# A change to a kernel

A Trainium2 kernel in Tile for eight cores. Each change is traced through the code before it is run; then its result is given, and at the end why.

## The inputs

From the reference program:

~~~python
D_MODEL = 1024
BATCH = 1
SEQ = 512
DEPTH = 1
CONV_WIDTH = D_MODEL // 2
CONV_KERNEL = 31
N_HEADS = 8
HEAD_DIM = 64
ATT_WIDTH = N_HEADS * HEAD_DIM
N_BRANCH = 2
D_FF = -(-8 * D_MODEL // (3 * 256)) * 256
IN_COLS = 2 * CONV_WIDTH + 3 * ATT_WIDTH + N_BRANCH * D_MODEL
Q_BLOCK = 128
EPS = 1e-6
FOX_HEADS = 8
FOX_WIDTH = FOX_HEADS * HEAD_DIM
DIFF_HEADS = 4
DIFF_QK_DIM = 64
DIFF_V_DIM = 2 * DIFF_QK_DIM
DIFF_WIDTH = DIFF_HEADS * DIFF_V_DIM
MIX_WIDTH = FOX_WIDTH + DIFF_WIDTH
D_FF_2 = ((8 * D_MODEL + 767) // 768) * 256
BLOCK_Q = 128
NEG_INF = -1e30
SPLIT_SIZES = (
    FOX_WIDTH,
    FOX_WIDTH,
    FOX_WIDTH,
    FOX_HEADS,
    2 * DIFF_HEADS * DIFF_QK_DIM,
    2 * DIFF_HEADS * DIFF_QK_DIM,
    DIFF_WIDTH,
)
IN_WIDTH = sum(SPLIT_SIZES)
_drawn_inputs = setup_float32
def setup_float32(seed=0):
    out = dict(first_inputs(seed))
    for name, value in second_inputs(seed + 1).items():
        if name != "x":
            out[name + "_2"] = value
    return out
def setup_float32(seed=0):
    import zlib
    import numpy as np
    out = dict(_drawn_inputs(seed))
    spreads = {}
    factors = {'pre_mix_g': 4.247,
     'post_mix_g': 4.002,
     'pre_ffn_g': 4.256,
     'post_ffn_g': 5.415,
     'conv_b': 4.513,
     'conv_ln_g': 7.31,
     'conv_ln_b': 7.859,
     'mix_norm_g_2': 4.346,
     'lambda_q1_2': 200.0,
     'lambda_k1_2': 4.554,
     'lambda_q2_2': 84.72,
     'lambda_k2_2': 23.272,
     'diff_norm_g_2': 24.225,
     'ffn_norm_g_2': 5.349,
     'final_norm_g_2': 23.182}
    for name, (base, spread) in spreads.items():
        noise = np.random.default_rng([zlib.crc32(name.encode()), seed]).standard_normal(out[name].shape)
        drawn = base * np.exp(spread * noise) if base else spread * noise
        out[name] = __import__('jax').numpy.asarray(drawn.astype(out[name].dtype))
    for name, factor in factors.items():
        out[name] = (out[name] * factor).astype(out[name].dtype)
    return out
def setup_inputs():
    return {k: jnp.asarray(v).astype(jnp.bfloat16) for k, v in setup_float32(0).items()}
~~~

## The kernel

This version passes the check below.

~~~python
import contextlib
import ml_dtypes
import numpy as np
from concourse import bass, mybir
from concourse.libnrt import PhysicalAddress, get_dma_mask_from_physical, logical_to_physical_core_id
BF = mybir.dt.bfloat16
H = mybir.dt.float16
F32 = mybir.dt.float32
A = mybir.ActivationFunctionType
OP = mybir.AluOpType
AX = mybir.AxisListType
G = [list(range(8))]
ALL = ("core_a", "core_b", "hbm")
EPS = 1e-6
NEG = -1e30
def input_shard_spec():
    return {
        "ada_w": (None, ALL, None),
        "c": (None, ALL),
        "conv_w": (None, None, ALL),
        "conv_b": (None, ALL),
        "w_ffn_out": (None, ALL, None),
        "b_forget_2": (None, ALL),
        "w_gate_2": (None, None, ALL),
        "w_up_2": (None, None, ALL),
        "w_down_2": (None, ALL, None),
    }
I32 = mybir.dt.int32
ET = mybir.EngineType
def _consts():
    b = ml_dtypes.bfloat16
    i = np.arange(128)
    up = lambda m: m.astype(np.float32)
    ident = np.eye(128, dtype=np.float32)
    ones = np.ones((128, 128), np.float32)
    negtri = -up(i[:, None] >= i[None, :])
    mask_s = np.where(i[:, None] >= i[None, :], NEG, 0.0)
    mask_q = np.where(i[None, :] > i[:, None], NEG, 0.0)
    id2 = 0.5 * up((i[:, None] % 64) == np.arange(64)[None, :])
    tri = up(i[:, None] <= i[None, :])
    cb = np.concatenate([negtri, -ones, mask_s, mask_q, tri, id2], 1).astype(b)
    t = np.arange(512, dtype=np.float64)
    kd = np.zeros((8, 2, 512), np.float16)
    for r in range(8):
        v = t * 2.0 ** (-2.0 * (r // 2 + 1))
        hi = v.astype(np.float16)
        kd[r, 0] = hi
        kd[r, 1] = v - hi.astype(np.float64)
    return ident.astype(b), cb, kd
def kernel(tc, ins, outs):
    nc = tc.nc
    out = outs[0]
    pid = nc.partition_id()
    id_np, cb_np, kd_np = _consts()
    id_d = nc.inline_tensor(id_np, name="c_id")
    cb_d = nc.inline_tensor(cb_np, name="c_cb")
    kd_d = nc.inline_tensor(kd_np, name="c_kd")
    order = {ET.PE, ET.Activation, ET.DVE, ET.Pool, ET.SP}
    with (
        tc.sbuf_pool(name="sb", bufs=1) as sb,
        tc.psum_pool(name="ps", bufs=8) as pp,
        contextlib.ExitStack() as region,
    ):
        region.enter_context(tc.manual_schedule(engines=order))
        V_, S_, P_, T_ = nc.vector, nc.scalar, nc.gpsimd, nc.tensor
        def T(name, shape, dt=BF, tag=None, bufs=1):
            return sb.tile(shape, dt, name=name, tag=tag or name, bufs=bufs)
        def bank(dt=F32):
            return pp.tile([128, 512 if dt == F32 else 1024], dt, tag="b", name="bank")
        def exch(pairs, **kw):
            with tc.collective(replica_groups=G, shared_outs=[o for o, _ in pairs], sems=len(pairs)) as cc:
                inc = [
                    cc.remote_dma_broadcast_einops(o, i, remote_sem=q, **kw) for q, (o, i) in zip(cc.sems, pairs)
                ]
                last = cc.last_trigger
                for q, n, (o, _) in zip(cc.sems, inc, pairs):
                    cc.wait_inc(q, n, acquire=[o])
            return last
        def held(dma, trigger):
            tc.add_manual_dep(
                dma.ins, trigger.ins.name,
                mybir.DependencyInfo(mybir.DependencyClass.Sync, mybir.DependencyReason.DATA), reason="send first",
            )
        def lnexp():
            S_.preload_act_table_set("natural_log_exp_and_others")
        crow = T("crow", [1, 128])
        nc.sync.dma_start(out=crow[:], in_=ins["c"][0:1, :])
        ada = T("ada", [128, 6144], tag="ada")
        S_.dma_start(out=ada[:, 0:2048], in_=ins["ada_w"][0, :, 0:2048])
        vecA = T("vecA", [64, 128])
        vecB = T("vecB", [64, 128])
        vo = {}
        def load_vecs(eng, tile, col, items):
            r0 = 0
            for name, rows in items:
                src = ins[name]
                d = tile[r0:r0 + rows, :]
                if name == "final_norm_g_2":
                    v = src[:].rearrange("(r c) -> r c", c=128)
                elif name in ("conv_ln_g", "conv_ln_b"):
                    v = src[0, :].rearrange("(r a p) -> a r p", r=8, a=4)
                    d = d.rearrange("a (r p) -> a r p", r=8)
                else:
                    v = src[0, :].rearrange("(r c) -> r c", c=128)
                eng.dma_start(out=d, in_=v)
                vo[name] = col + r0
                r0 += rows
        V_.memset(vecA[:], 0.0)
        load_vecs(nc.sync, vecA, 0, [("ada_b", 48), ("pre_mix_g", 8)])
        ident = T("ident", [128, 128])
        nc.sync.dma_start(out=ident[:], in_=id_d[:, :])
        xt = T("xt", [128, 4, 1024], tag="wo")
        xsrc = ins["x"][0].rearrange("(i p) d -> p i d", p=128)
        for i in range(4):
            (nc.sync if i % 2 else S_).dma_start(out=xt[:, i, :], in_=xsrc[:, i, :])
        w1 = T("w1", [128, 8, 320], tag="w1")
        w_in = ins["w_in"][0]
        src = w_in[:, 0:2560].rearrange("(k p) (j c) -> p k j c", p=128, j=5)
        for k in range(8):
            nc.sync.dma_start(
                out=w1[:, k, :].rearrange("p (j c) -> p j c", j=5), in_=src[:, k, :, bass.ds(pid * 64, 64)]
            )
        cwr = T("cwr", [33, 2, 64])
        P_.memset(cwr[:], 0.0)
        P_.memset(vecB[:], 0.0)
        for n, lo, hi in (("conv_w", 0, 31), ("conv_b", 32, 33)):
            src = ins[n][0] if n == "conv_w" else ins[n][0:1, :]
            P_.dma_start(out=cwr[lo:hi, :, :], in_=src.unsqueeze(1).to_broadcast([hi - lo, 2, 64]))
        load_vecs(P_, vecB, 64, [
            ("post_mix_g", 8), ("pre_ffn_g", 8), ("post_ffn_g", 8), ("mix_norm_g_2", 8), ("ffn_norm_g_2", 8),
            ("conv_ln_g", 4), ("conv_ln_b", 4), ("diff_norm_g_2", 1), ("final_norm_g_2", 8),
        ])
        wg1 = T("wg1", [128, 8, 256])
        cb = T("cb", [128, 704])
        nc.sync.dma_start(out=cb[:], in_=cb_d[:, :])
        for k in range(2):
            nc.sync.dma_start(
                out=wg1[:, 4 * k:4 * k + 4, :],
                in_=w_in[512 * k:512 * k + 512, 2560:4608].rearrange("(k p) c -> p k c", p=128)[
                    :, :, bass.ds(pid * 256, 256)
                ],
            )
        negtri, negones, mask_s, mask_q, tri = [cb[:, 128 * j:128 * j + 128] for j in range(5)]
        id2 = cb[:, 640:704]
        xs_tok = T("xs_tok", [64, 1024])
        nc.sync.dma_start(out=xs_tok[:], in_=ins["x"][0, bass.ds(pid * 64, 64), :])
        def rows(dst, src):
            for h in range(2):
                nc.sync.dma_start(out=dst[:, 512 * h:512 * h + 512], in_=src[:, 512 * h:512 * h + 512])
        wco = T("wco", [128, 4, 1024])
        wao = T("wao", [128, 4, 1024])
        for t, n in ((wco, "w_conv_out"), (wao, "w_att_out")):
            for a in range(4):
                nc.sync.dma_start(
                    out=t[:, a, :], in_=ins[n][0].rearrange("(r a p) c -> a r p c", r=8, a=4)[a]
                )
        for j in range(4):
            lo = 2048 + 1024 * j
            nc.sync.dma_start(out=ada[:, lo:lo + 1024], in_=ins["ada_w"][0, :, lo:lo + 1024])
        wo = T("wo", [128, 8, 1024], tag="wo")
        def load_wo(ks):
            return [nc.sync.dma_start(out=wo[:, k, :], in_=ins["w_o"][0, 128 * k:128 * k + 128, :]) for k in ks]
        load_wo(range(4))
        o1024 = T("o1024", [128, 128])
        o512 = T("o512", [128, 128])
        o128 = T("o128", [128, 128])
        ones = T("ones", [128, 128])
        zer = T("zer", [128, 512])
        V_.memset(zer[:], 0.0)
        V_.memset(ones[:], 1.0)
        epst = T("epst", [128, 1], F32)
        def warm(n, p=None):
            p = bank() if p is None else p
            for _ in range(n):
                T_.matmul(p[:], lhsT=zer[:, 0:128], rhs=zer[:], start=True, stop=True)
        warm(5)
        V_.memset(epst[:], EPS)
        V_.memset(o1024[:], 1.0 / 1024)
        V_.memset(o512[:], 1.0 / 512)
        V_.memset(o128[:], 1.0 / 128)
        lnexp()
        def rsqrt(dst, src, scale=1.0, bias=None):
            p = dst.shape[0]
            tmp = T("lnt", [128, 256], F32)
            t = tmp[0:p, 0:dst.shape[1]]
            S_.activation(out=t, in_=src, func=A.Ln, scale=scale, bias=epst[0:p, :] if bias is None else bias)
            S_.activation(out=dst, in_=t, func=A.Exp, scale=-0.5)
        U = T("U", [128, 560], H)
        P_.memset(U[:], 0.0)
        idh = T("idh", [128, 128], H)
        vT = T("vT", [128, 128], F32)
        pc_ = bank()
        T_.matmul(pc_[:, 0:1], lhsT=crow[:], rhs=ones[0:1, 0:1], start=True, stop=True)
        warm(4)
        def V(name, n):
            return vT[:, vo[name]:vo[name] + n]
        ce = T("ce", [128, 2], F32)
        cact = T("cact", [128, 2])
        V_.tensor_scalar(out=ce[:, 0:1], in0=pc_[:, 0:1], scalar1=-1.0, scalar2=80.0, op0=OP.mult, op1=OP.min)
        S_.activation(out=ce[:, 0:1], in_=ce[:, 0:1], func=A.Exp)
        V_.tensor_scalar(out=ce[:, 0:1], in0=ce[:, 0:1], scalar1=1.0, scalar2=None, op0=OP.add)
        V_.reciprocal(ce[:, 0:1], ce[:, 0:1])
        V_.tensor_tensor(out=ce[:, 1:2], in0=ce[:, 0:1], in1=pc_[:, 0:1], op=OP.mult)
        V_.tensor_copy(cact[:, 0:1], ce[:, 1:2])
        V_.tensor_tensor(out=cact[:, 1:2], in0=ce[:, 1:2], in1=cact[:, 0:1], op=OP.subtract)
        modp = T("modp", [128, 48], F32)
        modr = [T("modr0", [128, 8, 16], F32), T("modr1", [128, 8, 32], F32)]
        mod = T("mod", [128, 48], F32)
        def ada_mm(n, lo, hi):
            p = bank()
            for m in range(lo, hi):
                T_.matmul(p[:, 2 * m:2 * m + 2], lhsT=ada[:, m * 128:(m + 1) * 128], rhs=cact[:], start=True, stop=True)
            return p
        def ada_send(n, lo, hi, p):
            V_.tensor_reduce(
                out=modp[:, lo:hi], in_=p[:, 2 * lo:2 * hi].rearrange("p (f t) -> p f t", t=2), axis=AX.X, op=OP.add
            )
            exch([(modr[n][:], modp[:, lo:hi])], repeat="R p f -> S p R f")
        def ada_fin(n, lo, hi):
            V_.tensor_reduce(
                out=mod[:, lo:hi], in_=modr[n][:].rearrange("p r f -> p f r"), axis=AX.X, op=OP.add
            )
            V_.tensor_tensor(out=mod[:, lo:hi], in0=mod[:, lo:hi], in1=V("ada_b", 48)[:, lo:hi], op=OP.add)
        sh1, sc1, ga1, sh2, sc2, ga2 = [mod[:, 8 * j:8 * j + 8] for j in range(6)]
        ss = T("ss", [128, 4, 2], F32)
        st = T("st", [128, 4], F32)
        rs = T("rs", [128, 4], F32)
        junk = T("junk", [128, 1024], tag="snd", bufs=4)
        dg = [T("dg%d" % i, [128, 128], H) for i in range(4)]
        def x_stat(i):
            S_.activation(out=junk[:, 0:512], in_=xt[:, i, 0:512], func=A.Square, accum_out=ss[:, i, 0:1])
            V_.tensor_tensor_reduce(
                out=junk[:, 512:1024], in0=xt[:, i, 512:1024], in1=xt[:, i, 512:1024], scale=1.0, scalar=0.0,
                op0=OP.mult, op1=OP.add, accum_out=ss[:, i, 1:2],
            )
            V_.tensor_tensor(out=st[:, i:i + 1], in0=ss[:, i, 0:1], in1=ss[:, i, 1:2], op=OP.add)
        def x_fin(i):
            rsqrt(rs[:, i:i + 1], st[:, i:i + 1], scale=1.0 / 1024)
            V_.tensor_scalar(out=dg[i][:], in0=idh[:], scalar1=rs[:, i:i + 1], scalar2=None, op0=OP.mult)
            for ft in range(8):
                T_.matmul(
                    px[ft][:, i * 128:(i + 1) * 128], lhsT=xt[:, i, ft * 128:(ft + 1) * 128], rhs=dg[i][:],
                    start=True, stop=True,
                )
        x_stat(0)
        ada_send(0, 0, 16, ada_mm(0, 0, 16))
        warm(4)
        pva = bank(BF)
        T_.transpose(pva[:, 64:128], vecA[:], ident[0:64, 0:64])
        V_.tensor_copy(vT[:, 0:64], pva[:, 64:128])
        px = [bank() for _ in range(8)]
        x_stat(1)
        V_.tensor_copy(idh[:], ident[:])
        warm(5, px[7])
        x_fin(0)
        x_stat(2)
        x_fin(1)
        x_stat(3)
        ada_fin(0, 0, 16)
        x_fin(2)
        x_fin(3)
        g1 = T("g1", [128, 8], F32)
        V_.scalar_tensor_tensor(out=g1[:], in0=sc1, scalar=1.0, in1=V("pre_mix_g", 8), op0=OP.add, op1=OP.mult)
        hT = T("hT", [128, 8, 512], H, tag="h8", bufs=3)
        for ft in range(8):
            if ft % 2:
                S_.activation(
                    out=hT[:, ft, :], in_=px[ft][:], func=A.Identity, scale=g1[:, ft:ft + 1], bias=sh1[:, ft:ft + 1]
                )
            else:
                V_.tensor_scalar(
                    out=hT[:, ft, :], in0=px[ft][:], scalar1=g1[:, ft:ft + 1], scalar2=sh1[:, ft:ft + 1],
                    op0=OP.mult, op1=OP.add,
                )
        S_.preload_act_table_set("exp_and_others")
        pu, pqk = bank(), bank()
        cwT = T("cwT", [128, 34], F32)
        pcw = bank(BF)
        T_.transpose(pcw[:, 0:33], cwr[:].rearrange("p a b -> p (a b)"), ident[0:33, 0:33])
        V_.tensor_copy(cwT[:, 0:33], pcw[:, 0:33])
        wdg = T("wdg", [128, 8, 2, 64])
        P_.memset(wdg[64:128, 7, 1, :], 0.0)
        for h in range(2):
            for g in range(2):
                n = 8 - (h and g)
                P_.tensor_tensor(
                    out=wdg[64 * h:64 * h + 64, 0:n, g, :],
                    in0=id2[64 * h:64 * h + 64, :].unsqueeze(1).to_broadcast([64, n, 64]),
                    in1=cwT[64 * h:64 * h + 64, 16 * g + h:16 * g + h + 2 * n - 1:2].unsqueeze(2).to_broadcast(
                        [64, n, 64]
                    ),
                    op=OP.mult,
                )
        for k in range(8):
            for p, lo in ((pu, 0), (pqk, 128)):
                T_.matmul(p[:], lhsT=w1[:, k, lo:lo + 128], rhs=hT[:, k, :], start=(k == 0), stop=(k == 7))
        qT = T("qT", [64, 512], H)
        kT = T("kT", [64, 512], H)
        sg = T("sg", [64, 512], H)
        V_.tensor_copy(kT[:], pqk[64:128, :])
        S_.activation(out=sg[:], in_=pu[64:128, :], func=A.Tanh, scale=0.5)
        S_.activation(out=qT[:], in_=pqk[0:64, :], func=A.Copy, scale=0.125)
        S_.preload_act_table(A.Softplus)
        V_.scalar_tensor_tensor(out=U[0:64, 30:542], in0=sg[:], scalar=1.0, in1=pu[0:64, :], op0=OP.add, op1=OP.mult)
        V_.tensor_copy(U[64:128, 29:541], U[0:64, 30:542])
        pvv = bank()
        for j in range(4):
            for k in range(8):
                T_.matmul(
                    pvv[:, j * 64:(j + 1) * 64], lhsT=hT[:, k, j * 128:(j + 1) * 128], rhs=w1[:, k, 256:320],
                    start=(k == 0), stop=(k == 7),
                )
        zb = [None] * 4
        sp = [T("sp%d" % j, [128, 512], tag="sp", bufs=8) for j in range(4)]
        at = [T("at%d" % j, [128, 512], H, tag="sp", bufs=8) for j in range(4)]
        spl = [T("spl%d" % j, [128, 512], tag="rc", bufs=4) for j in range(4)]
        for j in (3, 2, 1, 0):
            zb[j] = bank()
            c0 = 128 * j
            T_.matmul(zb[j][:, c0:512], lhsT=kT[:, c0:c0 + 128], rhs=qT[:, c0:512], start=True, stop=False)
            T_.matmul(zb[j][:, c0:c0 + 128], lhsT=ident[:], rhs=mask_s, start=False, stop=True)
            sf32 = T("sf%d" % j, [128, 512], F32, tag="snd", bufs=4)
            S_.activation(out=sf32[:, c0:512], in_=zb[j][:, c0:512], func=A.Softplus)
            V_.tensor_copy(sp[j][:, c0:512], sf32[:, c0:512])
            V_.tensor_tensor(out=spl[j][:, c0:512], in0=sf32[:, c0:512], in1=sp[j][:, c0:512], op=OP.subtract)
        S_.preload_act_table_set("exp_and_others")
        pc, pc2 = bank(), pvv
        for m in range(8):
            lw = wdg[:, m, :, :].rearrange("p a b -> p (a b)")
            T_.matmul(pc[:], lhsT=lw, rhs=U[:, 2 * m:2 * m + 512], start=(m == 0), stop=(m == 7))
            T_.matmul(pc2[:, 256:272], lhsT=lw, rhs=U[:, 2 * m + 512:2 * m + 528], start=(m == 0), stop=(m == 7))
        vv = T("vv", [128, 4, 64], H)
        V_.tensor_copy(vv[:].rearrange("p a b -> p (a b)"), pvv[:, 0:256])
        su_ = T("su_", [64, 8, 64], H)
        cvb = T("cvb", [64, 512], F32, tag="snd", bufs=4)
        S_.activation(out=cvb[:, 0:496], in_=pc[64:128, 16:512], func=A.Identity, bias=cwT[64:128, 32:33])
        S_.activation(out=cvb[:, 496:512], in_=pc2[64:128, 256:272], func=A.Identity, bias=cwT[64:128, 32:33])
        V_.tensor_tensor(
            out=su_[:].rearrange("p s t -> p (s t)"), in0=pc[0:64, :], in1=cvb[:], op=OP.add
        )
        ru = T("ru", [128, 4, 64], H)
        tr = exch([(ru[:], su_[:])], rearrange="R (a p) S f -> S (R p) a f", sizes={"a": 4})
        held(load_wo(range(4, 8))[0], tr)
        pxs = bank(BF)
        T_.transpose(pxs[:, 512:576], vecB[:], ident[0:64, 0:64])
        for ft in range(8):
            T_.transpose(pxs[:, ft * 64:ft * 64 + 64], xs_tok[:, ft * 128:(ft + 1) * 128], ident[0:64, 0:64])
        V_.tensor_copy(vT[:, 64:128], pxs[:, 512:576])
        hl = T("hl", [128, 8], F32)
        V_.tensor_scalar(out=hl[:, 0:8], in0=vT[:, vo["conv_ln_g"]:vo["conv_ln_g"] + 8], scalar1=0.5, scalar2=None, op0=OP.mult)
        def mean_of(p, src, w, nk):
            for k in range(nk):
                T_.matmul(p, lhsT=w[:], rhs=src[:, k, :], start=(k == 0), stop=(k == nk - 1))
        for j in (3, 2, 1, 0):
            for i in range(3, j - 1, -1):
                for l, h in enumerate((spl, sp)):
                    T_.matmul(
                        zb[j][:, 128 * i:512], lhsT=negtri if i == j else negones, rhs=h[i][:, 128 * i:512],
                        start=False, stop=(i == j and l == 1), skip_group_check=True,
                    )
            S_.activation(out=at[j][:, 128 * j:512], in_=zb[j][:, 128 * j:512], func=A.Exp)
        sgate = [T("sgate%d" % j, [128, 8, 64], H) for j in range(2)]
        rgate = [T("rgate%d" % j, [128, 8, 64], H) for j in range(2)]
        def gate_mm(p, j, ks):
            for k in ks:
                T_.matmul(
                    p[:], lhsT=wg1[:, k, j * 128:(j + 1) * 128], rhs=hT[:, k, :], start=(k == 0), stop=(k == 7)
                )
        def gate_out(p, j):
            S_.activation(out=sgate[j][:], in_=p[:].rearrange("p (s t) -> p s t", s=8), func=A.Tanh, scale=0.5)
        pg0, pg1 = bank(), bank()
        pm = bank()
        mean_of(pm[:, 0:64], ru, o512, 4)
        uc = T("uc", [128, 4, 64], F32)
        V_.tensor_tensor(
            out=uc[:], in0=ru[:], in1=pm[:, 0:64].unsqueeze(1).to_broadcast([128, 4, 64]), op=OP.subtract
        )
        usq = T("usq", [128, 4, 64])
        S_.activation(out=usq[:], in_=uc[:], func=A.Square)
        gate_mm(pg0, 0, range(4))
        pm2 = pm
        mean_of(pm2[:, 64:128], usq, o512, 4)
        nx = T("nx", [128, 64], F32)
        ny = T("ny", [128, 64], I32)
        nt = T("nt", [128, 64], F32)
        nyf = ny[:].bitcast(F32)
        V_.tensor_scalar(out=nx[:], in0=pm2[:, 64:128], scalar1=EPS, scalar2=None, op0=OP.add)
        V_.tensor_scalar(
            out=ny[:], in0=nx[:].bitcast(I32), scalar1=-0.5, scalar2=1597463007.0, op0=OP.mult, op1=OP.add
        )
        for _ in range(2):
            V_.tensor_tensor(out=nt[:], in0=nyf, in1=nyf, op=OP.mult)
            V_.scalar_tensor_tensor(out=nt[:], in0=nt[:], scalar=-0.5, in1=nx[:], op0=OP.mult, op1=OP.mult)
            V_.scalar_tensor_tensor(out=nyf, in0=nt[:], scalar=1.5, in1=nyf, op0=OP.add, op1=OP.mult)
        V_.tensor_tensor(out=uc[:], in0=uc[:], in1=nyf.unsqueeze(1).to_broadcast([128, 4, 64]), op=OP.mult)
        po = bank()
        for j in range(4):
            T_.matmul(
                po[0:64, 128 * j:512], lhsT=vv[:, j, :], rhs=at[j][:, 128 * j:512], start=(j == 0), stop=(j == 3)
            )
        so = T("so", [64, 8, 64], H)
        S_.activation(out=so[:].rearrange("p s t -> p (s t)"), in_=po[0:64, :], func=A.Copy)
        ro = T("ro", [128, 4, 64], H)
        exch([(ro[:], so[:])], rearrange="R (a p) S f -> S (R p) a f", sizes={"a": 4})
        xs = T("xs", [128, 8, 64], F32)
        S_.activation(out=xs[:].rearrange("p a b -> p (a b)"), in_=pxs[:, 0:512], func=A.Copy)
        gate_mm(pg0, 0, range(4, 8))
        gate_out(pg0, 0)
        wh = T("wh", [128, 4, 64], F32)
        th = T("th", [128, 4, 64], F32)
        us = T("us", [128, 4, 64], H)
        for a in range(4):
            V_.tensor_scalar(
                out=wh[:, a, :], in0=uc[:, a, :], scalar1=hl[:, a:a + 1], scalar2=hl[:, 4 + a:5 + a],
                op0=OP.mult, op1=OP.add,
            )
            S_.activation(
                out=th[:, a, :], in_=uc[:, a, :], func=A.Tanh, scale=hl[:, a:a + 1], bias=hl[:, 4 + a:5 + a]
            )
        gate_mm(pg1, 1, range(8))
        gate_out(pg1, 1)
        tr = exch(
            [(rgate[j][:], sgate[j][:]) for j in range(2)],
            rearrange="R P S F -> S P R F",
        )
        wf = T("wf", [128, 8, 2, 352])
        fsrc = ins["w_ffn_in"][0].rearrange("(k p) (j c) -> p k j c", p=128, j=2)
        for k in range(8):
            d = nc.sync.dma_start(out=wf[:, k, :, :], in_=fsrc[:, k, :, bass.ds(pid * 352, 352)])
            if k == 0:
                held(d, tr)
        wd = T("wd", [128, 3, 1024], tag="wd")
        for m, q in enumerate((128, 128, 96)):
            rows(wd[0:q, m, :], ins["w_ffn_out"][0, 128 * m:128 * m + q, :])
        lnexp()
        V_.scalar_tensor_tensor(out=us[:], in0=th[:], scalar=1.0, in1=wh[:], op0=OP.add, op1=OP.mult)
        def shard_mm(ps, w, src, nk):
            for m in range(8):
                w0 = 64 * (m % (8 // len(ps)))
                for k in range(nk):
                    T_.matmul(
                        ps[m * len(ps) // 8][:, w0:w0 + 64], lhsT=w[:, k, m * 128:(m + 1) * 128], rhs=src(k),
                        start=(k == 0), stop=(k == nk - 1),
                    )
        pcv, pa = bank(), bank()
        shard_mm([pa], wao, lambda k: ro[:, k, :], 4)
        shard_mm([pcv], wco, lambda k: us[:, k, :], 4)
        pad = ada_mm(1, 16, 48)
        m1 = T("m1", [128, 8, 64], H, tag="snd", bufs=4)
        m2 = T("m2", [128, 8, 64], H, tag="snd", bufs=4)
        mg = T("mg", [128, 8, 64], H)
        v3 = lambda p: p[:].rearrange("p (m t) -> p m t", m=8)
        pj = lambda p, j: p[:].rearrange("p (r j t) -> p r j t", r=4, j=2)[:, :, j, :]
        for m, r0, p in ((m1, 4, pa), (m2, 0, pcv)):
            for j in range(2):
                g = rgate[j][:, r0:r0 + 4]
                V_.scalar_tensor_tensor(
                    out=m[:, j:8:2, :], in0=g, scalar=1.0, in1=pj(p, j), op0=OP.add, op1=OP.mult
                )
        V_.tensor_tensor(out=mg[:], in0=m1[:], in1=m2[:], op=OP.add)
        ada_send(1, 16, 48, pad)
        py = [bank(), bank()]
        shard_mm(py, wo, lambda k: mg[:, k, :], 8)
        ada_fin(1, 16, 48)
        gg1 = T("gg1", [128, 8], F32)
        V_.scalar_tensor_tensor(out=gg1[:], in0=ga1, scalar=0.5, in1=V("post_mix_g", 8), op0=OP.mult, op1=OP.mult)
        gg2 = T("gg2", [128, 8], F32)
        V_.tensor_tensor(out=gg2[:], in0=ga2, in1=V("post_ffn_g", 8), op=OP.mult)
        g2 = T("g2", [128, 8], F32)
        V_.scalar_tensor_tensor(out=g2[:], in0=sc2, scalar=1.0, in1=V("pre_ffn_g", 8), op0=OP.add, op1=OP.mult)
        sh2h = T("sh2h", [128, 8], H)
        V_.tensor_copy(sh2h[:], sh2)
        cnt = [0]
        sent = []
        HALF = (slice(0, 4), slice(4, 8))
        def yv(ps, h):
            return ps[h][:, 0:256].rearrange("p (m t) -> p m t", m=4)
        def rstd_of(parts, half=1.0, w0=7):
            cnt[0] += 1
            n = cnt[0]
            sq = T("sq%d" % n, [128, 8, 64], tag="sq", bufs=2)
            for src, z in zip(parts, HALF):
                S_.activation(out=sq[:, z, :], in_=src, func=A.Square, scale=half)
            p = bank()
            warm(1)
            mean_of(p[:, 0:64], sq, o1024, 8)
            warm(w0)
            r = T("rr%d" % n, [128, 64], H, tag="rr", bufs=2)
            rsqrt(r[:], p[:, 0:64])
            return r[:].unsqueeze(1)
        def bc(v):
            return v.unsqueeze(2).to_broadcast([128, v.shape[1], 64])
        def residual(ps, gg, xin, name, half=1.0):
            xo = T(name, [128, 8, 64], F32, tag="xres", bufs=4)
            if gg is None:
                for h, z in enumerate(HALF):
                    V_.tensor_tensor(out=xo[:, z, :], in0=yv(ps, h), in1=xin[:, z, :], op=OP.add)
                return xo
            yg = T(name + "g", [128, 8, 64], H, tag="yg")
            r = rstd_of([yv(ps, 0), yv(ps, 1)], half)
            for h, z in enumerate(HALF):
                V_.tensor_tensor(out=yg[:, z, :], in0=yv(ps, h), in1=bc(gg[:, z]), op=OP.mult)
            for z in HALF:
                V_.tensor_tensor(out=yg[:, z, :], in0=yg[:, z, :], in1=r.to_broadcast([128, 4, 64]), op=OP.mult)
                V_.tensor_tensor(out=xo[:, z, :], in0=yg[:, z, :], in1=xin[:, z, :], op=OP.add)
            return xo
        def norm_gather(xin, g, name, sh=None):
            cuts = ((0, 2), (2, 4), (4, 8))
            hs = [T(name + "h%d" % q, [128, hi - lo, 64], H, tag="hsh%d" % q, bufs=2) for q, (lo, hi) in enumerate(cuts)]
            ha = T(name, [128, 8, 512], H, tag="h8", bufs=3)
            xg = T(name + "x", [128, 8, 64], H, tag="yg")
            r = rstd_of([xin[:, z, :] for z in HALF], 1.0, 9)
            for z in HALF:
                V_.tensor_tensor(out=xg[:, z, :], in0=xin[:, z, :], in1=bc(g[:, z]), op=OP.mult)
            for q, (lo, hi) in enumerate(cuts):
                V_.tensor_tensor(
                    out=hs[q][:], in0=xg[:, lo:hi, :], in1=r.to_broadcast([128, hi - lo, 64]), op=OP.mult
                )
                if sh is not None:
                    V_.tensor_tensor(out=hs[q][:], in0=hs[q][:], in1=bc(sh[:, lo:hi]), op=OP.add)
            sent[:] = [exch([(ha[:, lo:hi, :], hs[q][:]) for q, (lo, hi) in enumerate(cuts)], repeat="R p k t -> S p k (R t)")]
            return ha
        MS = (128, 128, 96)
        def ffn(ha, wi, wdn, name):
            pg = [bank() for _ in range(6)]
            def up(m, j, k):
                T_.matmul(
                    pg[2 * m + j][0:MS[m], :], lhsT=wi[:, k, j, 128 * m:128 * m + MS[m]], rhs=ha[:, k, :],
                    start=(k == 0), stop=(k == 7),
                )
            for k in range(4):
                for m in range(3):
                    for j in range(2):
                        up(m, j, k)
            S_.preload_act_table(A.Silu)
            z = [T(name + "z%d" % m, [128, 512], H, tag="z%d" % m) for m in range(3)]
            for m in range(3):
                q = MS[m]
                for j in range(2):
                    for k in range(4, 8):
                        up(m, j, k)
                zs = T(name + "zs%d" % m, [128, 512], H, tag="zs", bufs=2)
                S_.activation(out=zs[0:q, :], in_=pg[2 * m][0:q, :], func=A.Silu)
                V_.tensor_tensor(out=z[m][0:q, :], in0=pg[2 * m + 1][0:q, :], in1=zs[0:q, :], op=OP.mult)
            lnexp()
            cuts = ((0, 2), (2, 4), (4, 6), (6, 7), (7, 8))
            snd = [
                T(name + "snd%d" % q, [128, 8, hi - lo, 64], H, tag="snd" if q < 4 else "snd4", bufs=4 if q < 4 else 1)
                for q, (lo, hi) in enumerate(cuts)
            ]
            rcv = [
                T(name + "rcv%d" % q, [128, 8, 64 * (hi - lo)], H, tag="rc" if q < 4 else "rc4", bufs=4 if q < 4 else 1)
                for q, (lo, hi) in enumerate(cuts)
            ]
            def down(p, ft, m):
                q = MS[m]
                T_.matmul(
                    p[:], lhsT=wdn[0:q, m, 128 * ft:128 * ft + 128], rhs=z[m][0:q, :], start=(m == 0), stop=(m == 2)
                )
            pd = [bank(), bank()]
            for m in range(3):
                for h in range(2):
                    down(pd[h], h, m)
            for ft in range(2, 8):
                pd.append(bank())
                for m in range(3):
                    down(pd[ft], ft, m)
            for ft in range(8):
                c, (lo, _) = [(c, z_) for c, z_ in enumerate(cuts) if z_[0] <= ft < z_[1]][0]
                if ft % 2 == 0:
                    S_.activation(out=snd[c][:, :, ft - lo, :], in_=v3(pd[ft]), func=A.Copy)
                else:
                    V_.tensor_copy(snd[c][:, :, ft - lo, :], v3(pd[ft]))
            sent[:] = [exch(
                [(rcv[c][:], snd[c][:].rearrange("p s f t -> p s (f t)")) for c in range(5)],
                rearrange="R P S F -> S P R F",
            )]
            ps = [bank(), bank()]
            for c, (lo, hi) in enumerate(cuts):
                w0 = 64 * (lo % 4)
                for r in range(8):
                    T_.matmul(
                        ps[lo // 4][:, w0:w0 + 64 * (hi - lo)], lhsT=ident[:], rhs=rcv[c][:, r, :],
                        start=(r == 0), stop=(r == 7),
                    )
            return ps
        x1 = residual(py, gg1[:], xs, "x1", 0.5)
        h2a = norm_gather(x1, g2[:], "h2a", sh2h[:])
        w2 = T("w2", [128, 8, 449], tag="w1")
        w_in2 = ins["w_in_2"][0].rearrange("(k p) c -> p k c", p=128)
        fj = w_in2[:, :, 0:1536].rearrange("p k (j c) -> p k j c", j=3)
        dj = w_in2[:, :, 1544:2568].rearrange("p k (j c) -> p k j c", j=2)
        for k in range(8):
            d = nc.sync.dma_start(
                out=w2[:, k, 0:192].rearrange("p (j c) -> p j c", j=3), in_=fj[:, k, :, bass.ds(pid * 64, 64)]
            )
            if k == 0:
                held(d, sent[0])
            nc.sync.dma_start(
                out=w2[:, k, 321:449].rearrange("p (j c) -> p j c", j=2), in_=dj[:, k, :, bass.ds(pid * 64, 64)]
            )
        nc.sync.dma_start(out=w2[:, :, 192:193], in_=w_in2[:, :, 1536:1544][:, :, bass.ds(pid, 1)])
        nc.sync.dma_start(
            out=w2[:, :, 193:321], in_=w_in2[:, :, 2568:3080][:, :, bass.ds((pid // 2) * 128, 128)]
        )
        wo2 = T("wo2", [128, 8, 1024])
        def load_wo2(ks):
            fox = ins["w_out_2"][0, 0:512, :].rearrange("(r a p) c -> a r p c", r=8, a=4)
            return [
                nc.sync.dma_start(
                    out=wo2[:, k, :], in_=fox[k] if k < 4 else ins["w_out_2"][0, 128 * k:128 * k + 128, :]
                )
                for k in ks
            ]
        load_wo2(range(4, 7))
        lamv = T("lamv", [1, 4, 64])
        for j, n in enumerate(("lambda_q1_2", "lambda_k1_2", "lambda_q2_2", "lambda_k2_2")):
            P_.dma_start(out=lamv[:, j, :], in_=ins[n][0:1, :])
        bfr = T("bfr", [128, 1])
        P_.dma_start(out=bfr[:], in_=ins["b_forget_2"][0:1, 0:1].to_broadcast([128, 1]))
        kaf = T("kaf", [66, 512], H)
        qaf = T("qaf", [66, 512], H)
        kad = T("kad", [66, 512], H)
        qad = T("qad", [66, 512], H)
        P_.dma_start(out=kad[64:66, :], in_=kd_d[bass.ds(pid, 1), :, :].rearrange("o a b -> (o a) b"))
        P_.memset(qaf[64:66, :], 1.0)
        P_.memset(qad[64:66, :], 1.0)
        cf = T("cf", [1, 128], F32)
        P_.memset(cf[:], 1.0)
        py = ffn(h2a, wf, wd, "f1")
        held(load_wo2((7, 0, 1, 2, 3))[0], sent[0])
        lp = T("lp", [1, 2, 64], F32)
        V_.tensor_tensor(out=lp[:], in0=lamv[:, 0:4:2, :], in1=lamv[:, 1:4:2, :], op=OP.mult)
        le = T("le", [1, 2], F32)
        V_.tensor_reduce(out=le[:], in_=lp[:], axis=AX.X, op=OP.add)
        S_.activation(out=le[:], in_=le[:], func=A.Exp)
        lam = T("lam", [1, 2], F32)
        V_.scalar_tensor_tensor(
            out=lam[:, 0:1], in0=le[:, 0:1], scalar=0.2, in1=le[:, 1:2], op0=OP.add, op1=OP.subtract
        )
        lsc = T("lsc", [1, 4], F32)
        V_.tensor_scalar(out=lam[:, 1:2], in0=lam[:, 0:1], scalar1=-1.0, scalar2=None, op0=OP.mult)
        V_.scalar_tensor_tensor(
            out=lsc[:, 0:1], in0=lam[:, 0:1], scalar=1.0, in1=lam[:, 1:2], op0=OP.max, op1=OP.max
        )
        V_.reciprocal(lsc[:, 0:1], lsc[:, 0:1])
        V_.tensor_tensor(out=lsc[:, 1:2], in0=lsc[:, 0:1], in1=lam[:, 0:1], op=OP.mult)
        V_.scalar_tensor_tensor(
            out=lsc[:, 2:3], in0=lsc[:, 0:1], scalar=EPS, in1=lsc[:, 0:1], op0=OP.mult, op1=OP.mult
        )
        nbf = T("nbf", [128, 1], F32)
        V_.tensor_scalar(out=nbf[:], in0=bfr[:], scalar1=-1.0, scalar2=None, op0=OP.mult)
        x2 = residual(py, gg2[:], x1, "x2")
        h3a = norm_gather(x2, V("mix_norm_g_2", 8), "h3a")
        wf2 = T("wf2", [128, 8, 2, 352], tag="ada")
        for k in range(8):
            for j, n in enumerate(("w_gate_2", "w_up_2")):
                d = nc.sync.dma_start(out=wf2[:, k, j, :], in_=ins[n][0, 128 * k:128 * k + 128, :])
                if k == j == 0:
                    held(d, sent[0])
        wd2 = T("wd2", [128, 3, 1024], tag="wd")
        for m, q in enumerate((128, 128, 96)):
            nc.sync.dma_start(out=wd2[0:q, m, :], in_=ins["w_down_2"][0, 128 * m:128 * m + q, :])
        tokw = lambda k, j: h3a[:, k, 128 * j:128 * j + 128]
        B = [bank() for _ in range(8)]
        pl = B[0]
        T_.matmul(pl[:, 0:3], lhsT=cf[:], rhs=lsc[:, 0:3], start=True, stop=True)
        lsb = T("lsb", [128, 3], F32)
        V_.tensor_copy(lsb[:], pl[:, 0:3])
        dgn = T("dgn", [128, 1], F32)
        V_.tensor_scalar(out=dgn[:], in0=V("diff_norm_g_2", 1), scalar1=0.8, scalar2=None, op0=OP.mult)
        pqd, pqf, pvv = B[1:3], B[3], B[4:6]
        def qk_mm(p, lo, ks, t0=0, t1=512):
            for k in ks:
                T_.matmul(
                    p[:, 0:t1 - t0], lhsT=w2[:, k, lo:lo + 128], rhs=h3a[:, k, t0:t1], start=(k == 0), stop=(k == 7)
                )
        def v_mm(j):
            c = 193 * (j % 2)
            for k in range(8):
                T_.matmul(
                    pvv[j // 2][:, c:c + 193], lhsT=tokw(k, j), rhs=w2[:, k, 128:321], start=(k == 0), stop=(k == 7)
                )
        qs = 0.125
        qk_mm(pqd[0], 321, range(4), 0, 256)
        qk_mm(pqd[1], 321, range(4), 256, 512)
        qk_mm(pqf, 0, range(4))
        qk_mm(pqd[0], 321, range(4, 8), 0, 256)
        qk_mm(pqd[1], 321, range(4, 8), 256, 512)
        S_.activation(out=qad[0:64, 0:256], in_=pqd[0][0:64, 0:256], func=A.Copy, scale=qs)
        V_.tensor_copy(kad[0:64, 256:512], pqd[1][64:128, 0:256])
        S_.activation(out=qad[0:64, 256:512], in_=pqd[1][0:64, 0:256], func=A.Copy, scale=qs)
        V_.tensor_copy(kad[0:64, 0:256], pqd[0][64:128, 0:256])
        class Head:
            def __init__(self, q, k, name):
                self.q, self.k = q, k
                self.nm = T(name + "nm", [128, 4], F32)
                self.l = T(name + "l", [128, 4], F32)
                self.e = [T(name + "e%d" % i, [128, 512], H, tag="sp", bufs=8) for i in range(4)]
                self.d = T(name + "d", [128, 4, 128], H)
                self.t = [T(name + "t%d" % i, [128, 512], H, tag="rc" if i < 2 else "snd", bufs=4) for i in range(4)]
            def rows(self, i, p):
                n = 128 * (i + 1)
                T_.matmul(p[:, 0:n], lhsT=self.q[:, 128 * i:n], rhs=self.k[:, 0:n], start=True, stop=False)
                T_.matmul(p[:, 128 * i:n], lhsT=ident[:], rhs=mask_q, start=False, stop=True)
                z = slice(i, i + 1)
                V_.tensor_reduce(out=self.nm[:, z], in_=p[:, 0:n], axis=AX.X, op=OP.max, negate=True)
                S_.activation(
                    out=self.e[i][:, 0:n], in_=p[:, 0:n], func=A.Exp, bias=self.nm[:, z], accum_out=self.l[:, z]
                )
            def inv(self, i0, i1):
                z = slice(i0, i1)
                V_.reciprocal(self.l[:, z], self.l[:, z])
                for i in range(i0, i1):
                    V_.tensor_scalar(
                        out=self.d[:, i, :], in0=idh[:], scalar1=self.l[:, i:i + 1], scalar2=None, op0=OP.mult
                    )
            def cols(self, i, p, act):
                n = 128 * (i + 1)
                for j in range(i + 1):
                    z = slice(128 * j, 128 * j + 128)
                    T_.matmul(p[:, z], lhsT=self.e[i][:, z], rhs=self.d[:, i, :], start=True, stop=True)
                if act:
                    S_.activation(out=self.t[i][:, 0:n], in_=p[:, 0:n], func=A.Copy)
                else:
                    V_.tensor_copy(self.t[i][:, 0:n], p[:, 0:n])
            def pv(self, po, w, i, c):
                for j in range(i + 1):
                    T_.matmul(
                        po[:, c:c + 128], lhsT=w(j), rhs=self.t[i][:, 128 * j:128 * j + 128],
                        start=(j == 0), stop=(j == i),
                    )
        hd = Head(qad, kad, "d")
        hf = Head(qaf, kaf, "f")
        pv4 = [p[:, 0:386].rearrange("p (j c) -> p j c", j=2) for p in pvv]
        fy = T("fy", [128, 4], F32)
        fa = T("fa", [128, 4], F32)
        va = T("va", [128, 4, 64], H)
        dv = T("dv", [128, 4, 128], H)
        HB = (slice(0, 2), slice(2, 4))
        def fy_of(h):
            V_.tensor_scalar(
                out=fy[:, HB[h]], in0=pv4[h][:, :, 64], scalar1=-1.0, scalar2=nbf[:, 0:1], op0=OP.mult, op1=OP.add
            )
        v_mm(0)
        v_mm(1)
        fy_of(0)
        S_.activation(out=dv[:, HB[0], :], in_=pv4[0][:, :, 65:193], func=A.Copy)
        hd.rows(0, B[0])
        S_.activation(out=va[:, HB[0], :], in_=pv4[0][:, :, 0:64], func=A.Copy)
        hd.rows(1, B[1])
        v_mm(2)
        hd.rows(2, B[2])
        v_mm(3)
        fy_of(1)
        V_.scalar_tensor_tensor(out=fa[:], in0=fy[:], scalar=-1.0, in1=fy[:], op0=OP.mult, op1=OP.min)
        S_.activation(out=fa[:], in_=fa[:], func=A.Exp)
        S_.activation(out=fa[:], in_=fa[:], func=A.Ln, bias=1.0)
        hd.rows(3, B[6])
        fs = T("fs", [128, 4], F32)
        V_.scalar_tensor_tensor(out=fs[:], in0=fy[:], scalar=0.0, in1=fa[:], op0=OP.max, op1=OP.add)
        fh = T("fh", [128, 2, 4], H)
        V_.tensor_copy(fh[:, 0, :], fs[:])
        V_.tensor_tensor(out=fh[:, 1, :], in0=fs[:], in1=fh[:, 0, :], op=OP.subtract)
        qk_mm(pqf, 0, range(4, 8))
        S_.activation(out=qaf[0:64, :], in_=pqf[0:64, :], func=A.Copy, scale=qs)
        hd.inv(0, 3)
        pcs = B[7]
        for j in range(4):
            for h in range(2):
                T_.matmul(
                    pcs[:, j:4], lhsT=ones[:] if j else tri, rhs=fh[:, h, 0:4 - j],
                    start=(j == h == 0), stop=(j == 3 and h == 1),
                )
        warm(1, B[4])
        hd.cols(0, B[0], True)
        hd.cols(1, B[1], True)
        warm(1, B[4])
        cs2 = T("cs2", [128, 4, 2], H)
        V_.tensor_copy(cs2[:, :, 0], pcs[:, 0:4])
        V_.tensor_tensor(out=cs2[:, :, 1], in0=pcs[:, 0:4], in1=cs2[:, :, 0], op=OP.subtract)
        hd.inv(3, 4)
        for j in range(4):
            T_.matmul(pcs[64:66, 128 * j:128 * j + 128], lhsT=cs2[:, j, :], rhs=idh[:], start=True, stop=True)
        V_.tensor_copy(kaf[0:64, :], pqf[64:128, :])
        S_.activation(out=kaf[64:66, :], in_=pcs[64:66, :], func=A.Copy)
        hd.cols(2, B[2], False)
        hd.cols(3, B[6], True)
        warm(1, B[4])
        S_.activation(out=dv[:, HB[1], :], in_=pv4[1][:, :, 65:193], func=A.Copy)
        S_.activation(out=va[:, HB[1], :], in_=pv4[1][:, :, 0:64], func=A.Copy)
        hf.rows(0, B[0])
        hf.rows(1, B[1])
        hf.rows(2, B[3])
        hf.inv(0, 2)
        dvj = lambda j: dv[:, j, :]
        pod = [B[7], B[2]]
        for i in range(3):
            hd.pv(pod[0], dvj, i, 128 * i)
        sd = T("sd", [128, 8, 64], H)
        sd2 = sd[:].rearrange("p s t -> p (s t)")
        rd = T("rd", [128, 8, 64], H)
        hd.pv(pod[1], dvj, 3, 0)
        S_.activation(out=sd2[:, 0:384], in_=pod[0][:, 0:384], func=A.Copy)
        S_.activation(out=sd2[:, 384:512], in_=pod[1][:, 0:128], func=A.Copy)
        exch([(rd[:], sd[:])], rearrange="R P S F -> S P R F")
        hf.rows(3, B[4])
        hf.inv(2, 3)
        hf.cols(0, B[6], True)
        hf.cols(1, B[5], False)
        warm(1, B[7])
        hf.inv(3, 4)
        hf.cols(2, B[0], True)
        hf.cols(3, B[1], False)
        pof = [B[3], B[4]]
        vaj = lambda j: va[:, j, :]
        sf = T("sf", [64, 8, 64], H)
        sf2 = sf[:].rearrange("p s t -> p (s t)")
        for i in range(3):
            hf.pv(pof[0][0:64], vaj, i, 128 * i)
        hf.pv(pof[1][0:64], vaj, 3, 0)
        dt_ = T("dt_", [128, 4, 64], F32, tag="th")
        do_ = T("do_", [128, 4, 64], F32, tag="wh")
        V_.tensor_scalar(out=dt_[:], in0=rd[:, 1:8:2, :], scalar1=lsb[:, 1:2], scalar2=None, op0=OP.mult)
        V_.scalar_tensor_tensor(
            out=do_[:], in0=rd[:, 0:8:2, :], scalar=lsb[:, 0:1], in1=dt_[:], op0=OP.mult, op1=OP.subtract
        )
        S_.activation(out=sf2[:, 0:384], in_=pof[0][0:64, 0:384], func=A.Copy)
        V_.tensor_copy(sf2[:, 384:512], pof[1][0:64, 0:128])
        dsq = T("dsq", [128, 256])
        S_.activation(out=dsq[:], in_=do_[:].rearrange("p a b -> p (a b)"), func=A.Square)
        rf = T("rf", [128, 4, 64], H)
        exch([(rf[:], sf[:])], rearrange="R (a p) S f -> S (R p) a f", sizes={"a": 4})
        pds = bank()
        T_.matmul(pds[:, 0:256], lhsT=o128[:], rhs=dsq[:], start=True, stop=True)
        warm(3)
        dr = T("dr", [128, 256], F32)
        rsqrt(dr[:], pds[:, 0:256], bias=lsb[:, 2:3])
        dn = T("dn", [128, 4, 64], H)
        V_.scalar_tensor_tensor(
            out=dn[:].rearrange("p a b -> p (a b)"), in0=do_[:].rearrange("p a b -> p (a b)"), scalar=dgn[:, 0:1],
            in1=dr[:], op0=OP.mult, op1=OP.mult,
        )
        py = [bank(), bank()]
        shard_mm(py, wo2, lambda k: rf[:, k, :] if k < 4 else dn[:, k - 4, :], 8)
        x3 = residual(py, None, x2, "x3")
        h4a = norm_gather(x3, V("ffn_norm_g_2", 8), "h4a")
        py = ffn(h4a, wf2, wd2, "f2")
        x4 = residual(py, None, x3, "x4")
        sq = T("sq9", [128, 8, 64], tag="sq", bufs=2)
        for z in HALF:
            S_.activation(out=sq[:, z, :], in_=x4[:, z, :], func=A.Square)
        xg = T("x5g", [128, 8, 64], H, tag="yg")
        for z in HALF:
            V_.tensor_tensor(out=xg[:, z, :], in0=x4[:, z, :], in1=bc(V("final_norm_g_2", 8)[:, z]), op=OP.mult)
        prc = bank()
        for h in range(2):
            for k in range(8):
                T_.matmul(
                    prc[64 * h:64 * h + 64, 0:1], lhsT=sq[:, k, :], rhs=o1024[:, 0:1], start=(k == 0), stop=(k == 7)
                )
        rc = T("rc_", [128, 1], F32)
        rsqrt(rc[:], prc[:, 0:1])
        ot = T("ot", [128, 512])
        oa = T("oa", [128, 4, 1024], tag="ada")
        pts = [bank(H) for q in range(2)]
        for q in range(2):
            for h in range(2):
                for k in range(2):
                    T_.transpose(pts[q][64 * h:64 * h + 64, 128 * k:128 * k + 128], xg[:, 4 * h + 2 * q + k, :], idh[:])
        V_.tensor_scalar(out=ot[:, 0:256], in0=pts[0][:, 0:256], scalar1=rc[:, 0:1], scalar2=None, op0=OP.mult)
        S_.activation(out=ot[:, 256:512], in_=pts[1][:, 0:256], func=A.Copy, scale=rc[:, 0:1])
        with tc.collective(replica_groups=G, shared_outs=[oa[:]], sems=4) as cc:
            for arm in tc.SwitchCoreId([ET.Pool], n=256):
                phys = [logical_to_physical_core_id(lg, arm.node_id_4 & 1) for lg in range(128)]
                me = phys.index(arm.pa.phys)
                chip = phys[me - me % 8:me - me % 8 + 8]
                masks = [get_dma_mask_from_physical(c, chip[0]) for c in chip]
                to = PhysicalAddress.from_phys(chip[0])
                r = me % 8
                row = 64 * (r % 2)
                for c in range(4):
                    h, q = c // 2, c % 2
                    cc.remote_dma(
                        oa[row:row + 64, r // 2, 256 * c:256 * c + 256], ot[64 * h:64 * h + 64, 256 * q:256 * q + 256],
                        remote_sem=cc.sems[c], pid=to.pnc, routing_id=to.rid, dma_engine_mask=masks[r],
                    )
                if r == 0:
                    for c in range(4):
                        cc.wait_inc(
                            cc.sems[c], sum(m.bit_count() for m in masks), acquire=[oa[:, :, 256 * c:256 * c + 256]]
                        )
        with tc.If(pid == 0):
            od = out[0].rearrange("(s p) c -> p s c", p=128)
            for c in range(4):
                z = slice(256 * c, 256 * c + 256)
                (S_ if c % 2 else nc.sync).dma_start(out=od[:, :, z], in_=oa[:, :, z])
~~~

## The check

Each version is built for the chip and then run in the instruction-level simulator with its race detector on. The run must end, and the outputs must be finite and agree with the reference within bounds. A version can fail by a data race, a semaphore race, a deadlock, NaN or inf, wrong values, a read of memory that it has not written, or a refusal by the build. The simulator fills memory that was never written with NaN and refuses most reads of bytes that still belong to an earlier tile. Tile gives a tile its slot at its first write; tiles of one tag take their slots in the order in which the code first writes them, while other ready work may be reordered; a deadlock over slots is found when the kernel is built. The race detector takes semaphore waits and drains, with what follows from them, as order. Queue order serves between TensorE's matmuls and transposes, except in the row-tile case below; on another engine it does not order a compute instruction's write after an earlier compute instruction's read, whatever the distance. It also counts as data races, when nothing orders them, two engines on one PSUM bank and 32-partition quadrant, reads included; two matmuls from different row tiles of one tiling mode into one bank and quadrant; and two Pool instructions in which different Q7 cores both read or both write the same 16 partitions, the cores being counted from each operand's start partition. A wait on an engine's compute instruction covers its earlier compute instructions. Most reads of SBUF or PSUM bytes last written under another tensor's name are refused, padding included.

## Change 1, to the kernel above

~~~diff
--- before.py
+++ after.py
@@ -699,12 +699,14 @@
                 self.e = [T(name + "e%d" % i, [128, 512], H, tag="sp", bufs=8) for i in range(4)]
                 self.d = T(name + "d", [128, 4, 128], H)
                 self.t = [T(name + "t%d" % i, [128, 512], H, tag="rc" if i < 2 else "snd", bufs=4) for i in range(4)]
-            def rows(self, i, p):
+            def rows(self, i, p, first=()):
                 n = 128 * (i + 1)
                 T_.matmul(p[:, 0:n], lhsT=self.q[:, 128 * i:n], rhs=self.k[:, 0:n], start=True, stop=False)
                 T_.matmul(p[:, 128 * i:n], lhsT=ident[:], rhs=mask_q, start=False, stop=True)
                 z = slice(i, i + 1)
                 V_.tensor_reduce(out=self.nm[:, z], in_=p[:, 0:n], axis=AX.X, op=OP.max, negate=True)
+                for o, src in first:
+                    S_.activation(out=o, in_=src, func=A.Copy)
                 S_.activation(
                     out=self.e[i][:, 0:n], in_=p[:, 0:n], func=A.Exp, bias=self.nm[:, z], accum_out=self.l[:, z]
                 )
@@ -715,15 +717,20 @@
                     V_.tensor_scalar(
                         out=self.d[:, i, :], in0=idh[:], scalar1=self.l[:, i:i + 1], scalar2=None, op0=OP.mult
                     )
-            def cols(self, i, p, act):
-                n = 128 * (i + 1)
-                for j in range(i + 1):
-                    z = slice(128 * j, 128 * j + 128)
-                    T_.matmul(p[:, z], lhsT=self.e[i][:, z], rhs=self.d[:, i, :], start=True, stop=True)
-                if act:
-                    S_.activation(out=self.t[i][:, 0:n], in_=p[:, 0:n], func=A.Copy)
-                else:
-                    V_.tensor_copy(self.t[i][:, 0:n], p[:, 0:n])
+            def cols(self, i, ps, act):
+                m = (i + 1) // len(ps)
+                for h, (p, on_act) in enumerate(zip(ps, act)):
+                    z0 = 128 * m * h
+                    for j in range(m):
+                        z = slice(z0 + 128 * j, z0 + 128 * j + 128)
+                        T_.matmul(
+                            p[:, 128 * j:128 * j + 128], lhsT=self.e[i][:, z], rhs=self.d[:, i, :], start=True, stop=True
+                        )
+                    o = self.t[i][:, z0:z0 + 128 * m]
+                    if on_act:
+                        S_.activation(out=o, in_=p[:, 0:128 * m], func=A.Copy)
+                    else:
+                        V_.tensor_copy(o, p[:, 0:128 * m])
             def pv(self, po, w, i, c):
                 for j in range(i + 1):
                     T_.matmul(
@@ -773,8 +780,8 @@
                     start=(j == h == 0), stop=(j == 3 and h == 1),
                 )
         warm(1, B[4])
-        hd.cols(0, B[0], True)
-        hd.cols(1, B[1], True)
+        hd.cols(0, [B[0]], (True,))
+        hd.cols(1, [B[1]], (True,))
         warm(1, B[4])
         cs2 = T("cs2", [128, 4, 2], H)
         V_.tensor_copy(cs2[:, :, 0], pcs[:, 0:4])
@@ -784,34 +791,35 @@
             T_.matmul(pcs[64:66, 128 * j:128 * j + 128], lhsT=cs2[:, j, :], rhs=idh[:], start=True, stop=True)
         V_.tensor_copy(kaf[0:64, :], pqf[64:128, :])
         S_.activation(out=kaf[64:66, :], in_=pcs[64:66, :], func=A.Copy)
-        hd.cols(2, B[2], False)
-        hd.cols(3, B[6], True)
+        hd.cols(2, [B[2]], (False,))
+        hd.cols(3, [B[6]], (True,))
         warm(1, B[4])
         S_.activation(out=dv[:, HB[1], :], in_=pv4[1][:, :, 65:193], func=A.Copy)
         S_.activation(out=va[:, HB[1], :], in_=pv4[1][:, :, 0:64], func=A.Copy)
         hf.rows(0, B[0])
         hf.rows(1, B[1])
         hf.rows(2, B[3])
-        hf.inv(0, 2)
-        dvj = lambda j: dv[:, j, :]
-        pod = [B[7], B[2]]
-        for i in range(3):
-            hd.pv(pod[0], dvj, i, 128 * i)
         sd = T("sd", [128, 8, 64], H)
         sd2 = sd[:].rearrange("p s t -> p (s t)")
         rd = T("rd", [128, 8, 64], H)
+        dvj = lambda j: dv[:, j, :]
+        pod = [B[7], B[2]]
+        hd.pv(pod[0], dvj, 0, 0)
+        hd.pv(pod[0], dvj, 1, 128)
+        hf.rows(3, B[4], [(sd2[:, 0:384], pod[0][:, 0:384])])
+        hd.pv(pod[0], dvj, 2, 256)
         hd.pv(pod[1], dvj, 3, 0)
-        S_.activation(out=sd2[:, 0:384], in_=pod[0][:, 0:384], func=A.Copy)
         S_.activation(out=sd2[:, 384:512], in_=pod[1][:, 0:128], func=A.Copy)
         exch([(rd[:], sd[:])], rearrange="R P S F -> S P R F")
-        hf.rows(3, B[4])
+        warm(1, B[5])
+        hf.inv(0, 2)
         hf.inv(2, 3)
-        hf.cols(0, B[6], True)
-        hf.cols(1, B[5], False)
-        warm(1, B[7])
+        hf.cols(0, [B[6]], (True,))
+        hf.cols(1, [B[5]], (False,))
         hf.inv(3, 4)
-        hf.cols(2, B[0], True)
-        hf.cols(3, B[1], False)
+        hf.cols(2, [B[0]], (True,))
+        hf.cols(3, [B[1], B[7]], (False, True))
+        warm(2, B[2])
         pof = [B[3], B[4]]
         vaj = lambda j: va[:, j, :]
         sf = T("sf", [64, 8, 64], H)
@@ -833,7 +841,7 @@
         exch([(rf[:], sf[:])], rearrange="R (a p) S f -> S (R p) a f", sizes={"a": 4})
         pds = bank()
         T_.matmul(pds[:, 0:256], lhsT=o128[:], rhs=dsq[:], start=True, stop=True)
-        warm(3)
+        warm(2)
         dr = T("dr", [128, 256], F32)
         rsqrt(dr[:], pds[:, 0:256], bias=lsb[:, 2:3])
         dn = T("dn", [128, 4, 64], H)
~~~

### Trace

1. The hunks, in order.
 - `rows` gains `first=()`: pairs copied by ScalarE between the VectorE max and the Exp.
 - `cols` takes a list of banks `ps` and a tuple of engine choices; each bank gets `m = (i + 1) // len(ps)` blocks at its columns from 0.
 - `hd.cols(0..3)` are rewritten to the new signature on B[0], B[1], B[2], B[6].
 - `hf.inv(0, 2)` moves down. `sd`, `sd2`, `rd` are named earlier. `hd.pv` for i = 0, 1 precede `hf.rows(3, B[4], [(sd2[:, 0:384], pod[0][:, 0:384])])`, and i = 2, 3 follow it. The separate copy of `sd2[:, 0:384]` is deleted.
 - `warm(1, B[5])` appears after the exchange of `sd`; `warm(1, B[7])` goes; `hf.cols(3, [B[1], B[7]], (False, True))` uses a second bank; `warm(2, B[2])` is added.
 - `warm(3)` becomes `warm(2)` after `pds`.

2. The `cols` arithmetic. For i = 0 with one bank, m = 1, z0 = 0: one matmul to p[:, 0:128], output t[0][:, 0:128]. For i = 2 with one bank, m = 3: blocks 0:128, 128:256, 256:384, copy of 384 columns. For `hf.cols(3, [B[1], B[7]], ...)`, m = 2: first bank z0 = 0, e[3] columns 0:128 and 128:256 into B[1][:, 0:256], VectorE copy to t[3][:, 0:256]; second bank z0 = 256, e[3] columns 256:384 and 384:512 into B[7][:, 0:256], ScalarE copy to t[3][:, 256:512]. All 512 columns of t[3] are written before `hf.pv(pof[1][0:64], vaj, 3, 0)` reads them. This is consistent with the old values.

3. Is any operand new to its engine? The added ScalarE copy reads fp32 PSUM and writes fp16 SBUF, the same kind of operand as the deleted copy. The Trainium skill's PSUM page gives ScalarE reads of PSUM at any dtype. Nothing here is refused.

4. Does moving `hf.inv(0, 2)` starve a reader? `inv` reads `l[:, 0:2]`, written by the Exp `accum_out` of `hf.rows(0)` and `hf.rows(1)`, both earlier. It writes d[:, 0:2, :], whose readers are `hf.cols(0, ...)` and `hf.cols(1, ...)`, both later. `inv(2, 3)` and `inv(3, 4)` have their l from rows 2 and 3, also earlier. The order holds.

5. B[4] in `hf.rows(3, B[4], ...)`. B[4] is `pvv[0]`; its readers are `fy_of(0)` and the dv and va copies for HB[0], all above, and the last `warm(1, B[4])` is on TensorE. The row-3 matmuls write after them with Tile's tracked dependencies, and `pof[1] = B[4]` is written after the Exp that reads it. B[5] is `pvv[1]`, read by the dv and va copies for HB[1] before `warm(1, B[5])`; `hf.cols(1, [B[5]], ...)` overwrites with start=True. Both close.

6. B[2] and the two warms. `pod[1]` is B[2]. `hd.pv(pod[1], dvj, 3, 0)` writes columns 0:128, the ScalarE copy to sd2[:, 384:512] reads them, and `warm(2, B[2])` comes after that copy in the code, so Tile records the write after the read. No data is lost there.

7. Does the ScalarE queue loop on the PE queue? In PE order: pv 0, pv 1, the two row-3 matmuls, pv 2, pv 3. In ScalarE order: Exps of rows 0 to 2, the copy from B[7], the Exp of row 3, then the copy from B[2]. The B[7] copy, placed after pv 0 and pv 1, can depend only on writes traced before it. The Exp needs the row-3 matmuls and the max. pv 2 waits for the B[7] copy because it overwrites what the copy reads. Every wait points back, so there is no cycle.

8. Who writes B[7] columns 0:384 before the moved copy reads them? The copy is traced inside `rows(3, ...)`, and its source is `pod[0][:, 0:384]`. The two calls above it are `hd.pv(pod[0], dvj, 0, 0)` and `hd.pv(pod[0], dvj, 1, 128)`. The first runs j = 0 and writes columns 0:128. The second runs j = 0, 1 and writes columns 128:256. The third, `hd.pv(pod[0], dvj, 2, 256)`, with j = 0..2, writes columns 256:384, and stands one line after the `rows(3, ...)` call.
 - Could the scheduler move pv 2 ahead? The region is `tc.manual_schedule(engines=order)` over all five engines, and the dependency recorded for that pair is write after read, so pv 2 comes after the copy on every schedule.

9. Do columns 256:384 of B[7] hold something written earlier under that same tile? B[7] is `pcs`, from `B = [bank() for _ in range(8)]`. Its earlier writes are `pcs[:, j:4]`, all within columns 0:4, and `T_.matmul(pcs[64:66, 128 * j:128 * j + 128], ...)`, which covers columns 0:512 on partitions 64 and 65 only. No `warm` before this point names B[7]: those printed name B[4]. `hf.cols(3, ...)` writes B[7] only later.
 So for columns 256:384, partitions 64 and 65 hold the forget-gate sums, and the other 126 partitions have no write under this tile. Their bytes in that physical bank come from earlier `bank()` tiles of tag "b".

10. Does any later line repair it? pv 2 fills columns 256:384 afterwards, but the copy to sd2[:, 0:384] is not repeated; the only other copy fills sd2[:, 384:512]. So sd2[:, 256:384], the tokens of the third query block, would go out in the exchange with stale contents even if the read were allowed. The check refuses most reads of bytes last written under another tensor's name, a ScalarE copy's among them, so the read itself stops the run before wrong values can be compared.

11. The remaining places. `cols(3)` into B[7] follows both the faulty copy and pv 2; it starts fresh groups in columns 0:256 and its copy reads exactly those. Slot order of tags "sp", "rc" and "snd" is unchanged: hf.e[0..3] in order, hf.t[0], t[1] under "rc", t[2], t[3] under "snd". `warm(2)` only drops one dummy matmul after `pds`. No further fault appears.

12. Weighing. The read of B[7][:, 256:384] ahead of pv 2 is certain on every schedule, and it is ordered, hence not a race. The stale sd2 values would come second. The forecast is that the ScalarE copy in `hf.rows(3, ...)` is refused for reading PSUM bytes that its tile has not written, on 126 of 128 partitions.

Verdict before the run: it reads memory that it has not written, or goes out of bounds (chance of passing: 3 in 100).

### Result

The version read memory that it had not written, or went out of bounds.

~~~text
concourse.bass_interp.WorkerFailure: Worker process crashed during simulation: 1 (exit code 1), 2 (exit code 1), 3 (exit code 1), 4 (exit code 1), 5 (exit code 1), 6 (exit code 1), 7 (exit code 1), 8 (exit code 1)
Worker 1 raised RuntimeError: Attempt to read data for psum tensor bank_1233 (id: 69) accessed memory that's potentially conflicting with
- bank_1178 (line 69, id: 61)
(The other workers' errors are in this exception's `raised`, and on stderr.)
~~~

## Trying a fix

Steps 8 and 9 found this: bank_1233 (id 69) is likely B[7], and bank_1178 (id 61) the earlier bank whose bytes remain in columns 256:384. The third block's product must precede the 384-column copy; moving that one call keeps the copy whole between max and Exp.

~~~diff
--- before.py
+++ after.py
@@ -807,6 +807,6 @@
         hd.pv(pod[0], dvj, 0, 0)
         hd.pv(pod[0], dvj, 1, 128)
+        hd.pv(pod[0], dvj, 2, 256)
         hf.rows(3, B[4], [(sd2[:, 0:384], pod[0][:, 0:384])])
-        hd.pv(pod[0], dvj, 2, 256)
         hd.pv(pod[1], dvj, 3, 0)
         S_.activation(out=sd2[:, 384:512], in_=pod[1][:, 0:128], func=A.Copy)
~~~

The three products now write columns 0:128, 128:256 and 256:384 of B[7] before the copy is traced, so Tile orders a read of 384 written columns after them. The row-3 matmuls stand behind one more product, whose inputs are ready from earlier calls, so no wait points forward. No tile or bank is added. A fault hidden until now in the split cols(3) on B[7] or in the moved warms is the remaining, small risk. Chance of passing: 94 in 100.

The patched version passed the check.

The pass confirms that tracing the third product before `rows` removes the refused read; the patched version was not run on a chip. The patch cures the fault: all 384 columns are written before the copy reads them. It gives up the place of one call, since the row-3 matmuls now stand behind the third product on TensorE. The split `cols(3)` and the moved warms passed together with it, and no run tested them alone. The code shows no other place to mend.

## Why change 1 failed

The rule that decides is the check's: most reads of bytes last written under another tensor's name are refused, and this ScalarE copy's is one of them. A copy traced before a matmul gets no dependency on it, so Tile could only order the third product after the read. Before the change, the copy of `sd2[:, 0:384]` stood below all the `hd.pv` calls, and Tile made it wait for every column.

A chip would be harmed: as the code stands, pv for i = 2 has to wait until the copy has read its columns, and no later line copies columns 256:384 again, so stale values for the third query block go out in the `sd` exchange (not run).

The trace in hindsight. The forecast was right. Steps 8 to 10 decided it, and they hold. Step 9's count of 126 partitions recounts correctly, 128 less partitions 64 and 65. Step 9's sentence on `warm` holds: between the creation of `B` and the copy, every `warm` names B[4], and `warm(1, B[5])` comes after the copy. The result settles that the read is refused before any values are compared.

To carry over. When a copy out of a PSUM bank is moved earlier past some of the matmuls that fill it, compare the partitions and columns it reads with those that the lines now above it write under that tile, and see that each was last written with the values the copy is meant to carry.
